# A change to a kernel

A Trainium2 kernel in raw Bass. Each change is traced through the code before it is run; then its result is given, and at the end why.

## The inputs

From the reference program:

~~~python
D_MODEL = 1024
BATCH = 1
SEQ = 256
DEPTH = 2
N_A_LAYERS = DEPTH // 2
N_B_LAYERS = DEPTH - N_A_LAYERS
N_DENSE_LAYERS = (DEPTH + 1) // 2
N_MOE_LAYERS = DEPTH // 2
N_META = 16
RG_BLOCK_WIDTH = 128
D_RNN = (4 * D_MODEL // 3) // RG_BLOCK_WIDTH * RG_BLOCK_WIDTH
N_RG_BLOCKS = D_RNN // RG_BLOCK_WIDTH
CONV_WIDTH = 4
RG_C = 8.0
N_HEADS = D_MODEL // 64
QK_NOPE = 64
QK_ROPE = 32
V_HEAD = 64
KV_LORA = D_MODEL // 4
Q_LORA = 3 * D_MODEL // 8
ROPE_THETA = 10000.0
Q_BLOCK = 128
D_FF = 3 * D_MODEL
N_EXPERTS = 8
TOP_K = 2
E_FF = 7 * D_MODEL // 2
RMS_EPS = 1e-6
kernel_name = "yoco_rglru_mla_moe_hybrid"
~~~

The reference program's inputs, by name, type and shape:

~~~text
x: float32 [1, 256, 1024]
meta_tokens: float32 [16, 1024]
a_pre_norm: float32 [1, 1024]
a_w_in: float32 [1, 1024, 2560]
a_conv_w: float32 [1, 4, 1280]
a_conv_b: float32 [1, 1280]
a_gate_a_w: float32 [1, 10, 128, 128]
a_gate_a_b: float32 [1, 1280]
a_gate_x_w: float32 [1, 10, 128, 128]
a_gate_x_b: float32 [1, 1280]
a_lambda: float32 [1, 1280]
a_w_out: float32 [1, 1280, 1024]
a_post_norm: float32 [1, 1024]
kv_norm: float32 [1024]
kv_w_dkv: float32 [1024, 288]
kv_latent_norm: float32 [256]
kv_w_ukv: float32 [256, 2048]
b_pre_norm: float32 [1, 1024]
b_w_dq: float32 [1, 1024, 384]
b_q_norm: float32 [1, 384]
b_w_uq: float32 [1, 384, 1536]
b_w_o: float32 [1, 1024, 1024]
b_post_norm: float32 [1, 1024]
f_pre_norm: float32 [1, 1024]
f_w_gate_up: float32 [1, 1024, 6144]
f_w_down: float32 [1, 3072, 1024]
f_post_norm: float32 [1, 1024]
m_pre_norm: float32 [1, 1024]
m_router_w: float32 [1, 1024, 8]
m_router_b: float32 [1, 8]
m_w_gate_up: float32 [1, 8, 1024, 7168]
m_w_down: float32 [1, 8, 3584, 1024]
m_post_norm: float32 [1, 1024]
~~~

## The kernel

This version passes the check below. Parts that the changes do not touch are left out, as marked.

~~~python
from contextlib import ExitStack
import numpy as np
import concourse.bass as bass
from concourse import mybir
ALU = mybir.AluOpType
ACT = mybir.ActivationFunctionType
F32 = mybir.dt.float32
F32R = mybir.dt.float32r
I32 = mybir.dt.int32
AX_X = mybir.AxisListType.X
P = 128
D = 1024
KD = D // P
META, SEQ = 16, 256
T = META + SEQ
TB = [(0, 128), (128, 128), (256, 16)]
RNN = 1280
RB = RNN // P
HB = RB // 2
CONV = 4
HEADS, NOPE, ROPE, VD = 16, 64, 32, 64
QK = NOPE + ROPE
LORA, QLORA = 256, 384
KL, KQ = LORA // P, QLORA // P
FF = 3072
KF = FF // P
NE, TOPK = 8, 2
EF = 3584
NT = 512
UT = EF // NT
KE = EF // P
EPS = 1e-6
CHUNK = 2048
RAW, SPLIT = 6, 3
LAG = 2
BANKS = 6
PARAM = {}
# ... lines 38 to 43 left out
NPARAM = _n
CONST = {}
# ... lines 46 to 50 left out
NCONST = _n
def chunk_plan():
    plan = [("xr", j, KD * 256) for j in range(RB // 2)]
# ... lines 54 to 61 left out
    plan += [("uq", j, KQ * 4 * QK) for j in range(4)]
    plan += [("b_out", j, KD * 256) for j in range(4)]
    return plan
PLAN = chunk_plan()
CH = {(name, j): n for n, (name, j, _) in enumerate(PLAN)}
NC0 = len(PLAN)
EC = 4 * UT + KE // 2
assert EC % RAW == 0 and EC % SPLIT == 0
def tile_plan():
    plan = [("hT", c, "V") for c in range(KD)]
    plan += [("xr", m, "A") for m in range(RB)]
    plan += [("y", 0, "A"), ("y", 1, "A")] + [(g, m, "A") for m in range(RB) for g in ("r", "i")]
    plan += [("y", m, "A") for m in range(2, RB)] + [("a_out", m, "A") for m in range(KD)]
    for j in range(KF // 2):
        plan += [("f_g", 2 * j, "A"), ("f_g", 2 * j + 1, "A"), ("f_u", 2 * j, "V"), ("f_u", 2 * j + 1, "V")]
    plan += [("f_down", m, "A") for m in range(KD)] + [("ckv", m, "A") for m in range(KL)] + [("krope", 0, "V")]
    plan += [("cq", m, "A") for m in range(KQ)]
    for half in range(2):
        plan += [("kn", 4 * half + m, "A") for m in range(4)] + [("v", (b, half), "A") for b in range(3)]
    def queries(g):
        return [("qn", 2 * g, "A"), ("qn", 2 * g + 1, "A"), ("qro", g, "V"), ("qsw", g, "V")]
    plan += queries(0)
    for h in range(HEADS):
        plan += [("s", (h, b), "V") for b in range(3)]
        if h % 4 == 1 and h // 4 < 3:
            plan += queries(h // 4 + 1)
        if h >= LAG:
            plan += [("pt", h - LAG, "A")]
        if h > LAG:
            plan += [("o", h - LAG - 1, "A")]
    for h in range(HEADS - LAG, HEADS):
        plan += [("pt", h, "A"), ("o", h - 1, "A")]
    plan += [("o", HEADS - 1, "A")]
    plan += [("b_out", m, "A") for m in range(KD)]
    return plan
TILES = tile_plan()
TN = {(name, j): n for n, (name, j, _) in enumerate(TILES)}
EMPTIED = [sum(x[2] == TILES[n][2] for x in TILES[:n + 1]) for n in range(len(TILES))]
NORMS = [("a", KD), ("ao", KD), ("f", KD), ("fo", KD), ("b", KD), ("ckv", KL), ("cq", KQ), ("bo", KD)]
NORM = {name: i for i, (name, _) in enumerate(NORMS)}
PARTS = [("a", KD), ("f", KD), ("kv", KD), ("b", KD), ("ckv", KL), ("cq", KQ), ("o", KD)]
PART = {name: sum(k for _, k in PARTS[:i]) for i, (name, _) in enumerate(PARTS)}
NORMED = PART
SCATTER = (2, 6, 10, 14, 18, 22)
GELUS = [(0, 8), (8, RB)]
RES = {"ao": 0, "fo": KD, "bo": 2 * KD}
SQ = {"a": 0, "f": KD, "b": 2 * KD, "m": 3 * KD}
def pieces(name, k, src, dst):
    if name == "dkr":
        s = src[:, 0:k * ROPE].rearrange("p (k n) -> p k n", k=k)
        d = dst[:, 0:k * 3 * ROPE].rearrange("p (k n) -> p k n", k=k)
        h = ROPE // 2
        return [(d[:, :, 0:h], s[:, :, h:ROPE]), (d[:, :, h:ROPE], s[:, :, 0:h]),
                (d[:, :, ROPE:2 * ROPE], s), (d[:, :, 2 * ROPE:3 * ROPE], s)]
    if name == "uq":
        s = src[:, 0:k * 4 * QK].rearrange("p (k h n) -> p k h n", k=k, h=4)
        d = dst[:, 0:k * 512].rearrange("p (k m) -> p k m", k=k)
        n, ro, sw = (d[:, :, a:b].rearrange("p k (h n) -> p k h n", h=4)
                     for a, b in ((0, 4 * NOPE), (4 * NOPE, 4 * QK), (4 * QK, 512)))
        h = ROPE // 2
        return [(n, s[:, :, :, 0:NOPE]), (ro, s[:, :, :, NOPE:QK]), (sw[:, :, :, 0:h], s[:, :, :, NOPE + h:QK]),
                (sw[:, :, :, h:ROPE], s[:, :, :, NOPE:NOPE + h])]
    if name == "ukv":
        out = []
        for r in range(k):
            s = src[:, r * D:(r + 1) * D].rearrange("p (h n) -> p h n", h=8)
            for part in range(2):
                d = dst[:, r * D + 512 * part:r * D + 512 * part + 512].rearrange("p (h n) -> p h n", h=8)
                out.append((d, s[:, :, 64 * part:64 * part + 64]))
        return out
    return [(dst, src)]
def yoco_kernel(nc, w, params, consts, gain_rows, x_tok, out):
    with ExitStack() as ctx:
        def sb(name, shape, dt=F32, stack=None):
            return (stack or ctx).enter_context(nc.sbuf_tensor(name, shape, dt))
        def sem(name):
            return ctx.enter_context(nc.semaphore(name))
# ... lines 139 to 141 left out
        par = sb("par", [P, NPARAM])
        con = sb("con", [P, NCONST])
        small = sb("small", [P, 256])
        banks = [ctx.enter_context(nc.psum_tensor(f"bank{i}", [P, 512], F32)) for i in range(8)]
        def pr(name, c=None):
            a, b = PARAM[name]
            return par[:, a:b] if c is None else par[:, a + c:a + c + 1]
        def cn(name):
            a, b = CONST[name]
            return con[:, a:b]
        ident, ones, eps = cn("ident"), cn("ones"), pr("eps")
        body = ExitStack()
        hT = sb("hT", [P, KD, T], stack=body)
        rstd = sb("rstd", [P, 2, T], stack=body)
        u_hi = sb("u_hi", [P, KD, T], F32R, stack=body)
        u_lo = sb("u_lo", [P, KD, T], F32R, stack=body)
        mix_sq = sb("mix_sq", [P, 2 * KD, T], stack=body)
        mix = mix_sq[:, 0:KD, :]
        sq = mix_sq[:, KD:2 * KD, :]
        with ExitStack() as ph:
            x_in = sb("x_in", [P, 3, D], stack=ph)
        with ExitStack() as ph:
            xr_gy = sb("xr_gy", [P, RB, T + CONV - 1], stack=ph)
            xc = sb("xc", [P, RB, T], stack=ph)
            xc_hi = sb("xc_hi", [P, RB, T], F32R, stack=ph)
            xc_lo = sb("xc_lo", [P, RB, T], F32R, stack=ph)
            ig = sb("ig", [P, RB, T], stack=ph)
        r_la = mix_sq[:, 0:RB, :]
        th = mix_sq[:, RB:RB + HB, :]
        with ExitStack() as ph:
            f_silu = sb("f_silu", [P, 2, T], stack=ph)
            f_h = sb("f_h", [P, 4, T], stack=ph)
            hid_hi = sb("hid_hi", [P, KF, T], F32R, stack=ph)
            hid_lo = sb("hid_lo", [P, KF, T], F32R, stack=ph)
        with ExitStack() as ph:
            qT_odd = sb("qT_odd", [QK, 4, T], stack=ph)
        with ExitStack() as ph:
# ... lines 179 to 196 left out
        SC = [(0, 128), (128, 256), (384, T)]
# ... lines 198 to 209 left out
        selT = sb("selT", [P, 3, P])
        grow = sb("grow", [P, D])
        rbias = sb("rbias", [P, NE])
        gw = sb("gw", [P, KD, NE])
        rt = sb("rt", [P, 10, 3 * NE])
        cur = sb("cur", [P, 8])
        rounds_i = sb("rounds_i", [1, 1], I32)
        landed = [sem(f"landed{i}") for i in range(RAW)]
        hi_done, lo_done = sem("hi_done"), sem("lo_done")
        in_const, in_par, in_x, in_rows = sem("in_const"), sem("in_par"), sem("in_x"), sem("in_rows")
        pe_done = sem("pe_done")
        emptied = {"A": sem("emptied_by_act"), "V": sem("emptied_by_dve")}
        dve_step = sem("dve_step")
        sq_ready, root_taken, norm_f32, act_hi, act_lo, res_scaled, res_done = (
            sem("sq_ready"), sem("root_taken"), sem("norm_f32"), sem("act_hi"), sem("act_lo"), sem("res_scaled"),
            sem("res_done"))
        conv_done, xc_hi_done, xc_lo_done = sem("conv_done"), sem("xc_hi_done"), sem("xc_lo_done")
        lam_abs, lam_exp = sem("lam_abs"), sem("lam_exp")
        loga_ready, a_ready, root_in, root_done, scan_done = (
# ... lines 229 to 243 left out
        y_done, added = sem("y_done"), sem("added")
        h_hi_done, xs_done = sem("h_hi_done"), sem("xs_done")
        pads_zeroed, mrs_done = sem("pads_zeroed"), sem("mrs_done")
        loop_step = sem("loop_step")
        fin_sum, fin_std, fin_done, out_written = (
            sem("fin_sum"), sem("fin_std"), sem("fin_done"), sem("out_written"))
        c8 = small[:, 0:RB]
        lt = [small[:, 16 * k + 16:16 * k + 16 + RB] for k in range(6)]
        smax, nbias, rsum, rcp = (small[:, 112 + 16 * k:112 + 16 * k + 9] for k in range(4))
        mss, mrs = small[:, 192:195], small[:, 208:211]
        def rows(a):
            return a.rearrange("(k p) n -> p k n", p=P)
        w_in, w_ao, w_gu, w_dn = (rows(w[n][0]) for n in ("a_w_in", "a_w_out", "f_w_gate_up", "f_w_down"))
        w_dq, w_uq, w_bo = (rows(w[n][0]) for n in ("b_w_dq", "b_w_uq", "b_w_o"))
        w_dkv, w_ukv = rows(w["kv_w_dkv"]), rows(w["kv_w_ukv"])
        ga, gx = (w[n][0].rearrange("n c d -> c n d") for n in ("a_gate_a_w", "a_gate_x_w"))
        def source(name, j):
            return {
                "xr": lambda: w_in[:, :, RNN + 256 * j:RNN + 256 * j + 256],
                "y": lambda: w_in[:, :, 256 * j:256 * j + 256],
                "ga": lambda: ga, "gx": lambda: gx,
                "a_out": lambda: w_ao[:, :, P * j:P * j + P],
                "f_gate": lambda: w_gu[:, :, 256 * j:256 * j + 256],
                "f_up": lambda: w_gu[:, :, FF + 256 * j:FF + 256 * j + 256],
                "f_down": lambda: w_dn[:, KD * (j % 3):KD * (j % 3) + KD, 256 * (j // 3):256 * (j // 3) + 256],
                "dkv": lambda: w_dkv[:, :, 0:LORA],
                "dkr": lambda: w_dkv[:, :, LORA:LORA + ROPE],
                "dq": lambda: w_dq[:, :, 256 * j:min(256 * j + 256, QLORA)],
                "ukv": lambda: w_ukv[:, :, D * j:D * j + D],
                "uq": lambda: w_uq[:, :, 4 * QK * j:4 * QK * (j + 1)],
                "b_out": lambda: w_bo[:, :, 256 * j:256 * j + 256],
            }[name]()
        def split_views(n, buf):
            name, j, cols = PLAN[n]
            k = source(name, j).shape[1]
            cols = {"dkr": KD * 3 * ROPE, "uq": KQ * 512}.get(name, cols)
            return buf[n % SPLIT][:, 0:cols].rearrange("p (k n) -> p k n", k=k)
# ... lines 281 to 283 left out
        def _(pe):
            count = [0]
            def mark(ins, *keys):
                ins.then_inc(pe_done, 1)
                count[0] += 1
                for key in keys:
                    step[key] = count[0]
            def bank_of(name, j):
                n = TN[(name, j)]
                if n >= BANKS:
                    pe.wait_ge(emptied[TILES[n - BANKS][2]], EMPTIED[n - BANKS])
                return banks[n % BANKS]
            def chunk(name, j):
                n = CH[(name, j)]
                pe.wait_ge(lo_done, n + 1)
                return split_views(n, w_hi), split_views(n, w_lo)
            def product(o, a, b, start, stop):
                nc.tensor.matmul(o, a[0], b[0], start=start, stop=False)
                nc.tensor.matmul(o, a[0], b[1], start=False, stop=False)
                return nc.tensor.matmul(o, a[1], b[0], start=False, stop=stop)
            def columns_tile(name, m, wc, c0, act, kn, width=P, *keys, need=None, ready=None):
                ps = bank_of(name, m)
                for k in range(kn):
                    if need:
                        pe.wait_ge(act_lo, PART[need] + k + 1)
                    if ready:
                        pe.wait_ge(ready, k + 1)
                    last = product(ps[0:width, 0:T], [x[:, k, c0:c0 + width] for x in wc],
                                   [x[:, k, 0:T] for x in act], k == 0, k == kn - 1)
                mark(last, ("tile", TN[(name, m)]), *keys)
            def sum_block(name, src, k):
                kn = NORMS[NORM[name]][1]
                ps = banks[6 + NORM[name] % 2]
                last = nc.tensor.matmul(ps[:, 0:T], ones, src, start=(k == 0), stop=(k == kn - 1))
                if k == kn - 1:
                    mark(last, ("sum", name))
            def sum_taken(name):
                for k in range(KD):
                    pe.wait_ge(sq_ready, SQ[name] + k + 1)
                    sum_block(name, sq[:, k, :], k)
            def sum_emptied(name, tile, m, src):
                pe.wait_ge(emptied["A"], EMPTIED[TN[(tile, m)]])
                sum_block(name, src, m)
            u = (u_hi, u_lo)
            pe.wait_ge(in_const, 16)
            pe.wait_ge(in_x, 48)
            for c in range(KD):
                ps = bank_of("hT", c)
                for b, (t0, n) in enumerate(TB):
                    last = nc.tensor.transpose(ps[:, t0:t0 + n], x_in[0:n, b, c * P:(c + 1) * P], ident[0:n, 0:n])
                mark(last, ("tile", TN[("hT", c)]))
            sum_taken("a")
            for j in range(RB // 2):
                wc = chunk("xr", j)
                for m in (2 * j, 2 * j + 1):
                    columns_tile("xr", m, wc, P * (m % 2), u, KD, P, *([("chunk", CH[("xr", j)])] if m % 2 else []),
                                 need=None if m else "a")
            for m in range(2):
                columns_tile("y", m, chunk("y", 0), P * m, u, KD, P, *([("chunk", CH[("y", 0)])] if m else []))
            wa, wx = chunk("ga", 0), chunk("gx", 0)
            for m in range(RB):
                pe.wait_ge(xc_lo_done, m + 1)
                for name, wc, key in (("r", wa, "ga"), ("i", wx, "gx")):
                    ps = bank_of(name, m)
                    last = product(ps[:, 0:T], [x[:, m, :] for x in wc], (xc_hi[:, m, :], xc_lo[:, m, :]), True, True)
                    mark(last, ("tile", TN[(name, m)]), *([("chunk", CH[(key, 0)])] if m == RB - 1 else []))
            for j in range(1, RB // 2):
                wc = chunk("y", j)
                for m in (2 * j, 2 * j + 1):
                    columns_tile("y", m, wc, P * (m % 2), u, KD, P, *([("chunk", CH[("y", j)])] if m % 2 else []))
            for m in range(KD):
                columns_tile("a_out", m, chunk("a_out", m), 0, (xc_hi, xc_lo), RB, P, ("chunk", CH[("a_out", m)]),
                             ready=None if m else z_lo)
                if m:
                    sum_emptied("ao", "a_out", m - 1, sq[:, m - 1, :])
            sum_emptied("ao", "a_out", KD - 1, sq[:, KD - 1, :])
            sum_taken("f")
            for j in range(KF // 2):
                for name, key in (("f_g", "f_gate"), ("f_u", "f_up")):
                    wc = chunk(key, j)
                    for m in (2 * j, 2 * j + 1):
                        columns_tile(name, m, wc, P * (m % 2), u, KD, P, *([("chunk", CH[(key, j)])] if m % 2 else []),
                                     need="f" if (name, m) == ("f_g", 0) else None)
            for q in range(KD // 2):
                ps = [bank_of("f_down", 2 * q + i) for i in range(2)]
                for r in range(3):
# ... lines 370 to 399 left out
            for k in range(KQ):
                sum_emptied("cq", "cq", k, sq[:, KL + k, :])
            pe.wait_ge(act_lo, PART["ckv"] + KL)
            for half in range(2):
                wc = chunk("ukv", half)
# ... lines 405 to 412 left out
            def turn_probs(h):
                pe.wait_ge(prob_done, h + 1)
                ps = bank_of("pt", h)
                p = s_sb[:, h % 3, :]
                for b, (t0, n) in enumerate(TB):
                    for kb in range(b + 1):
                        c, kn = SC[b][0] + P * kb, TB[kb][1]
                        o = (0, 144, 160)[kb] + t0
                        last = nc.tensor.transpose(ps[0:kn, o:o + n], p[0:n, c:c + kn], ident[0:n, 0:n])
                mark(last, ("tile", TN[("pt", h)]))
            def weigh(h):
                ps = bank_of("o", h)
                pe.wait_ge(emptied["A"], EMPTIED[TN[("pt", h)]])
                for kb, (t0, kn) in enumerate(TB):
                    o = (0, 144, 160)[kb] + t0
                    last = nc.tensor.matmul(ps[0:VD, t0:T], v_tok[0:kn, kb, VD * h:VD * h + VD], pT[0:kn, h % 2, o:o + T - t0],
                                            start=(kb == 0), stop=(kb == 2))
                mark(last, ("tile", TN[("o", h)]))
            pe.wait_ge(act_lo, PART["cq"] + KQ)
            def queries(g):
                wc = chunk("uq", g)
                for i, (name, m) in enumerate((("qn", 2 * g), ("qn", 2 * g + 1), ("qro", g), ("qsw", g))):
                    columns_tile(name, m, wc, P * i, (cq_hi, cq_lo), KQ, P, *([("chunk", CH[("uq", g)])] if i == 3 else []))
# ... lines 436 to 466 left out
            def token_squares(k):
                pe.wait_ge(sq_ready, SQ["m"] + k + 1)
                for b, (t0, n) in enumerate(TB):
                    last = nc.tensor.matmul(banks[6][0:n, 3 * NE + b:3 * NE + b + 1], sq[:, k, t0:t0 + n],
                                            ones[:, 0:1], start=False, stop=False)
                return last
# ... lines 473 to 496 left out
            def gather(half):
                for part, src in enumerate((h_thi, h_tlo)):
                    for b in range(3):
                        last = nc.tensor.matmul(banks[half][:, :], sel[:, b, :], src[:, b, NT * half:NT * half + NT],
                                                start=(part == 0 and b == 0), stop=(part == 1 and b == 2))
                return last
            def slot_norms():
                for b in range(3):
                    nc.tensor.matmul(banks[7][:, 1:2], sel[:, b, :].bitcast(F32), mrs[:, b:b + 1],
                                     start=(b == 0), stop=(b == 2))
            def turn_x(half):
                for f in range(4):
                    c = NT * half + P * f
                    last = nc.tensor.transpose(banks[2 + half][:, P * f:P * f + P], y_exp[:, c:c + P], ident)
                return last
            def scatter(bank, b, n):
                return nc.tensor.matmul(bank[:, :], selT[:, b, :], y_exp[:, NT * n:NT * n + NT], start=True, stop=True)
# ... lines 514 to 526 left out
                def emark(ins, *keys):
                    mark(ins, *(("e",) + key for key in keys))
                def echunk(c):
                    pe.wait_ge(lo_done, it * EC + (NC0 + c + 1))
                    s = (NC0 + c) % SPLIT
                    k = 4 if c < 4 * UT else 2
                    return [x[s][:].rearrange("p (k n) -> p k n", k=k) for x in (w_hi, w_lo)]
                pe.wait_ge(x_hi_done, it + 1)
                pe.wait_ge(x_lo_done, it + 1)
                def turn(j):
                    pe.wait_ge(eh_done, it * UT + (j + 1))
                    if j:
                        pe.wait_ge(eh_lo_done, it * UT + j)
                    for f in range(4):
                        last = nc.tensor.transpose(banks[6][:, P * f:P * f + P], e_h[:, j % 2, P * f:P * f + P], ident)
                    emark(last, ("turned", j))
# ... lines 543 to 606 left out
        def at(eng, *key):
            eng.wait_ge(pe_done, step[key if len(key) > 1 else key[0]])
        def at_tile(eng, name, j):
            at(eng, "tile", TN[(name, j)])
            return banks[TN[(name, j)] % BANKS]
        def at_expert(eng, it, *key):
            eng.wait_ge(pe_done, it * step["per_expert"] + step[("e",) + key])
        def at_last(eng, rounds, i):
            eng.wait_ge(pe_done, rounds * (NE * step["per_expert"]) + (step[("last_scattered", i)] - step["per_expert"]))
        def slot_free(eng, n):
            if n >= SPLIT:
                at(eng, "chunk", n - SPLIT)
        def slot_free_in_loop(eng, it, c):
            if c >= SPLIT:
                at_expert(eng, it, "chunk", c - SPLIT)
            else:
                eng.wait_ge(pe_done, it * step["per_expert"] + (step[("e", "chunk", EC + c - SPLIT)] - step["per_expert"]))
        @block.sync
        def _(sp):
            sp.dma_start(con[:], consts).then_inc(in_const, 16)
            for b, (t0, n) in enumerate(TB):
                sp.dma_start(x_in[0:n, b, :], x_tok[t0:t0 + n, :]).then_inc(in_x, 16)
            sp.dma_start(par[:], params).then_inc(in_par, 16)
            for n, (name, j, cols) in enumerate(PLAN):
                if n >= RAW:
                    sp.wait_ge(lo_done, n - RAW + 1)
                src = source(name, j)
                sp.dma_start(raw[n % RAW][:, 0:cols].rearrange("p (k n) -> p k n", k=src.shape[1]), src)\
                    .then_inc(landed[n % RAW], 16)
            def expert_loads(it, e, chunks=EC):
                up = w["m_w_gate_up"][0, bass.ds(e, 1)].rearrange("a (k p) n -> p (a k) n", p=P)
                dn = w["m_w_down"][0, bass.ds(e, 1)].rearrange("a (k p) n -> p (a k) n", p=P)
                for c in range(chunks):
                    slot = (NC0 + c) % RAW
                    sp.wait_ge(lo_done, it * EC + (NC0 + c - RAW + 1))
                    if c < 4 * UT:
                        j, g, kh = c // 4, c // 2 % 2, c % 2
                        src = up[:, 4 * kh:4 * kh + 4, EF * g + NT * j:EF * g + NT * j + NT]
                    else:
                        f = 2 * (c - 4 * UT)
                        src = dn[:, f:f + 2, :]
                    sp.dma_start(raw[slot][:].rearrange("p (k n) -> p k n", k=src.shape[1]), src)\
                        .then_inc(landed[slot], 16)
            with sp.Fori(0, NE) as e:
                expert_loads(e, e)
            sp.wait_ge(rounds_ready, 1)
            rounds = sp.value_load(rounds_i[0:1, 0:1], min_val=1, max_val=3)
            with sp.If(rounds > 1):
                with sp.Fori(1, rounds) as r:
                    with sp.Fori(0, NE) as e:
                        expert_loads(r * NE + e, e)
            expert_loads(rounds * NE, 0, 2)
            sp.wait_ge(fin_done, 1)
            sp.dma_start(out[0:P - META, :], y_acc[META:P, 0, :]).then_inc(out_written, 16)
            sp.wait_ge(fin_done, 2)
            sp.dma_start(out[P - META:2 * P - META, :], y_acc[:, 1, :]).then_inc(out_written, 16)
            sp.wait_ge(fin_done, 3)
            sp.dma_start(out[2 * P - META:SEQ, :], y_acc[0:META, 2, :]).then_inc(out_written, 16)
            sp.wait_ge(out_written, 48)
        @block.gpsimd
        def _(pool):
            pool.wait_ge(krope_done, 1)
            at(pool, "tile", TN[("cq", KQ - 1)])
            nc.gpsimd.tensor_copy(kT[NOPE:QK, :, :], rope_a[NOPE:QK, None, :].to_broadcast([ROPE, HEADS, T]))\
                .then_inc(krope_copied, 1)
            pool.wait_ge(res_done, RES["bo"] + 1)
            pool.dma_start(grow[:], gain_rows[0:1, 0:D].to_broadcast([P, D])).then_inc(in_rows, 16)
            pool.dma_start(rbias[:], gain_rows[0:1, D:D + NE].to_broadcast([P, NE])).then_inc(in_rows, 16)
            nc.gpsimd.memset(selT[:], 0.0).then_inc(selT_done, 1)
            nc.gpsimd.memset(y_exp[:], 0.0).then_inc(y_done, 2)
            pool.wait_ge(res_done, RES["bo"] + KD)
            nc.gpsimd.memset(y_acc[:], 0.0).then_inc(added, 1)
            nc.gpsimd.memset(h_tlo[:, 2, :].bitcast(F32), 0.0)
            at(pool, "logits")
            nc.gpsimd.memset(h_thi[:, 2, :].bitcast(F32), 0.0).then_inc(pads_zeroed, 1)
            for b, (t0, n) in enumerate(TB):
                pool.wait_ge(h_hi_done, b + 1)
                nc.gpsimd.tensor_tensor(h_tlo[0:n, b, :], h_tok[0:n, b, :], h_thi[0:n, b, :].bitcast(F32),
                                        ALU.subtract).then_inc(h_lo_done, 1)
        @block.scalar
        def _(act):
            issued = [0]
            def ahead(n):
                while issued[0] <= min(n, NC0 - 1):
                    c = issued[0]
                    name, j, cols = PLAN[c]
                    act.wait_ge(landed[c % RAW], 16 * (c // RAW + 1))
                    slot_free(act, c)
                    src, dst = raw[c % RAW][:, 0:cols], w_hi[c % SPLIT]
                    dst = dst[:, 0:cols] if name not in ("dkr", "uq") else dst[:, :]
                    for d, s in pieces(name, source(name, j).shape[1], src, dst):
                        last = nc.scalar.copy(d, s)
                    last.then_inc(hi_done, 1)
                    issued[0] += 1
            def empty(name, j, dst, func=ACT.Copy, rows=None, **kw):
                ps = at_tile(act, name, j)
                nc.scalar.activation(dst, ps[rows or slice(0, P), 0:dst.shape[-1]], func, **kw)\
                    .then_inc(emptied["A"], 1)
            def empty_squared(name, m, dst, square):
                ps = at_tile(act, name, m)
                nc.scalar.activation(dst, ps[:, 0:T], ACT.Copy)
                nc.scalar.activation(square, ps[:, 0:T], ACT.Square).then_inc(emptied["A"], 1)
            def squares(after, n):
                for k in range(KD):
                    act.wait_ge(after, n + k + 1)
                    nc.scalar.activation(sq[:, k, :], hT[:, k, :], ACT.Square).then_inc(sq_ready, 1)
            def root(name):
                i, kn = NORM[name], NORMS[NORM[name]][1]
                at(act, "sum", name)
                nc.scalar.activation(rstd[:, i % 2, :], banks[6 + i % 2][:, 0:T], ACT.Sqrt, bias=eps,
                                     scale=1.0 / (kn * P)).then_inc(root_taken, 1)
            def rounded(name, dst, src, kn):
                for k in range(kn):
                    act.wait_ge(norm_f32, NORMED[name] + k + 1)
                    nc.scalar.copy(dst[:, k, 0:T], src[:, k, :]).then_inc(act_hi, 1)
            primed = [0]
            def prime(func):
                c = 230 + primed[0]
                nc.scalar.activation(small[0:1, c:c + 1], eps[0:1, :], func)
                primed[0] += 1
            ahead(1)
            squares(emptied["V"], 0)
            ahead(2)
            act.wait_ge(in_par, 16)
            root("a")
            rounded("a", u_hi, sq, KD)
            act.wait_ge(lam_abs, 1)
            nc.scalar.activation(lt[2], lt[1], ACT.Exp, scale=-1.0).then_inc(lam_exp, 1)
            for j in range(RB // 2):
                ahead(CH[("xr", j)] + 2)
                for m in (2 * j, 2 * j + 1):
                    empty("xr", m, xr_gy[:, m, CONV - 1:])
                for m in range(2 * j - 2, 2 * j) if j else ():
                    act.wait_ge(conv_done, m + 1)
                    nc.scalar.copy(xc_hi[:, m, :], xc[:, m, :]).then_inc(xc_hi_done, 1)
            ahead(CH[("gx", 0)])
            for m in (RB - 2, RB - 1):
                act.wait_ge(conv_done, m + 1)
                nc.scalar.copy(xc_hi[:, m, :], xc[:, m, :]).then_inc(xc_hi_done, 1)
            prime(ACT.Sigmoid)
            def take_y(j):
                for m in (2 * j, 2 * j + 1):
                    empty("y", m, xr_gy[:, m, 0:T])
# ... lines 750 to 754 left out
            for half in range(2):
# ... lines 756 to 763 left out
                act.wait_ge(root_in, half + 1)
                nc.scalar.activation(th, th, ACT.Sqrt, scale=-1.0).then_inc(root_done, 1)
            ahead(CH[("y", 4)])
            take_y(3)
            for m0, m1 in GELUS:
# ... lines 769 to 771 left out
                y = xr_gy[:, m0:m1, 0:T]
                act.wait_ge(emptied["A"], EMPTIED[TN[("y", m1 - 1)]])
                nc.scalar.activation(y, y, ACT.Gelu_apprx_tanh).then_inc(gelu_done, 1)
            for m in range(RB):
# ... lines 776 to 786 left out
            def f_round(m):
                act.wait_ge(emptied["V"], EMPTIED[TN[("f_u", m)]])
                nc.scalar.copy(hid_hi[:, m, :], f_h[:, m % 4, :]).then_inc(fhi_done, 1)
            for j in range(KF // 2):
# ... lines 791 to 833 left out
            def take_queries(g):
                ahead(CH[("uq", g)])
                for m in (2 * g, 2 * g + 1):
                    ps = at_tile(act, "qn", m)
                    i = 2 * (m % 2)
                    nc.scalar.copy(qT[g % 2][0:NOPE, i, :], ps[0:NOPE, 0:T])
                    nc.scalar.copy(qT[g % 2][0:NOPE, i + 1, :], ps[NOPE:P, 0:T]).then_inc(emptied["A"], 1)
# ... lines 841 to 876 left out
            def split(it, c, free):
                slot = (NC0 + c) % RAW
                act.wait_ge(landed[slot], it * (16 * EC // RAW) + 16 * ((NC0 + c) // RAW + 1))
                free()
                nc.scalar.copy(w_hi[(NC0 + c) % SPLIT][:], raw[slot][:]).then_inc(hi_done, 1)
# ... lines 882 to 895 left out
            def take_slots(half):
                nc.scalar.copy(y_exp[:, NT * half:NT * half + NT], banks[half][:, :]).then_inc(xs_done, 1)
            def take_x():
                for k in range(KD):
                    last = nc.scalar.activation(x_hi[:, k, :], banks[2 + k // 4][:, P * (k % 4):P * (k % 4) + P], ACT.Copy,
                                                scale=pr("m_pre", k))
                last.then_inc(x_hi_done, 1)
# ... lines 903 to 953 left out
            act.wait_ge(fin_std, 1)
            nc.scalar.activation(mrs, mss, ACT.Sqrt, bias=eps, scale=1.0 / D).then_inc(fin_std, 1)
        @block.vector
        def _(dve):
            issued = [0]
            steps = [0]
            def link(ins):
                ins.then_inc(dve_step, 1)
                steps[0] += 1
                dve.wait_ge(dve_step, steps[0])
            def ahead(n):
                while issued[0] <= min(n, NC0 - 1):
                    c = issued[0]
                    name, j, cols = PLAN[c]
                    dve.wait_ge(hi_done, c + 1)
                    k = source(name, j).shape[1]
                    full = name in ("dkr", "uq")
                    src, hi, lo = raw[c % RAW][:, 0:cols], w_hi[c % SPLIT][:], w_lo[c % SPLIT][:]
                    if not full:
                        hi, lo = hi[:, 0:cols], lo[:, 0:cols]
                    for (d, s), (h, _) in zip(pieces(name, k, src, lo), pieces(name, k, src, hi.bitcast(F32))):
                        last = nc.vector.tensor_tensor(d, s, h, ALU.subtract)
                    last.then_inc(lo_done, 1)
                    issued[0] += 1
            def reciprocal_of_root(name):
                i = NORM[name]
                dve.wait_ge(root_taken, i + 1)
                link(nc.vector.reciprocal(rstd[:, i % 2, :], rstd[:, i % 2, :]))
                return rstd[:, i % 2, :]
            def scaled(dst, src, gain, k, r):
                return nc.vector.scalar_tensor_tensor(out=dst[:, k, :], in0=src[:, k, :], scalar=pr(gain, k),
                                                      in1=r, op0=ALU.mult, op1=ALU.mult)
            def normalise(parts, r):
                blocks = [(p, k) for p in parts for k in range(p[6])]
                for i in range(len(blocks) + 2):
                    if i < len(blocks):
                        (name, lo, hi, dst, src, gain, _), k = blocks[i]
                        scaled(dst, src, gain, k, r).then_inc(norm_f32, 1)
                    if i >= 2:
                        (name, lo, hi, dst, src, gain, _), k = blocks[i - 2]
                        dve.wait_ge(act_hi, PART[name] + k + 1)
                        nc.vector.tensor_tensor(lo[:, k, 0:T], dst[:, k, :], hi[:, k, 0:T].bitcast(F32),
                                                ALU.subtract).then_inc(act_lo, 1)
            def residual(name, gain):
                r = reciprocal_of_root(name)
                for k in range(KD + 1):
                    if k < KD:
                        scaled(mix, mix, gain, k, r).then_inc(res_scaled, 1)
                    if k:
                        dve.wait_ge(res_scaled, RES[name] + k)
                        nc.vector.tensor_tensor(hT[:, k - 1, :], hT[:, k - 1, :], mix[:, k - 1, :], ALU.add)\
                            .then_inc(res_done, 1)
                dve.wait_ge(res_done, RES[name] + KD)
            link(nc.vector.memset(small[:], 0.0))
            link(nc.vector.memset(rsum, 1.0))
            for c in range(KD):
                ps = at_tile(dve, "hT", c)
                nc.vector.tensor_copy(hT[:, c, :], ps[:, 0:T]).then_inc(emptied["V"], 1)
            link(nc.vector.memset(xr_gy[:, :, 0:CONV - 1], 0.0))
            ahead(1)
            dve.wait_ge(in_par, 16)
            link(nc.vector.tensor_scalar(lt[0], pr("lam"), -1.0, None, ALU.mult))
            nc.vector.tensor_tensor(lt[1], pr("lam"), lt[0], ALU.max).then_inc(lam_abs, 1)
            normalise([("a", u_lo, u_hi, sq, hT, "a_pre", KD)], reciprocal_of_root("a"))
            ahead(2)
            def softplus():
                dve.wait_ge(lam_exp, 1)
                link(nc.vector.tensor_scalar(lt[3], lt[2], 2.0, None, ALU.add))
                link(nc.vector.reciprocal(lt[3], lt[3]))
                link(nc.vector.tensor_tensor(lt[3], lt[2], lt[3], ALU.mult))
                link(nc.vector.tensor_tensor(lt[4], lt[3], lt[3], ALU.mult))
                link(nc.vector.tensor_scalar(lt[5], lt[4], 1.0 / 19, None, ALU.mult))
                for d in (17, 15, 13, 11, 9, 7, 5, 3):
                    link(nc.vector.scalar_tensor_tensor(out=lt[5], in0=lt[5], scalar=1.0 / d, in1=lt[4],
                                                        op0=ALU.add, op1=ALU.mult))
                link(nc.vector.scalar_tensor_tensor(out=lt[5], in0=lt[5], scalar=1.0, in1=lt[3],
                                                    op0=ALU.add, op1=ALU.mult))
                link(nc.vector.tensor_scalar(lt[0], lt[0], 0.0, None, ALU.max))
                link(nc.vector.scalar_tensor_tensor(out=c8, in0=lt[5], scalar=2.0, in1=lt[0],
                                                    op0=ALU.mult, op1=ALU.add))
                link(nc.vector.tensor_scalar(c8, c8, -8.0, None, ALU.mult))
            def conv(m):
                dve.wait_ge(emptied["A"], EMPTIED[TN[("xr", m)]])
                link(nc.vector.tensor_scalar(xc[:, m, :], xr_gy[:, m, 0:T], pr("conv_w", m), pr("conv_b", m),
                                             ALU.mult, ALU.add))
                for k in range(1, CONV):
                    ins = nc.vector.scalar_tensor_tensor(out=xc[:, m, :], in0=xr_gy[:, m, k:k + T],
                                                         scalar=pr("conv_w", RB * k + m), in1=xc[:, m, :],
                                                         op0=ALU.mult, op1=ALU.add)
                    if k < CONV - 1:
                        link(ins)
                ins.then_inc(conv_done, 1)
            def conv_low(m):
                dve.wait_ge(xc_hi_done, m + 1)
                nc.vector.tensor_tensor(xc_lo[:, m, :], xc[:, m, :], xc_hi[:, m, :].bitcast(F32), ALU.subtract)\
                    .then_inc(xc_lo_done, 1)
# ... lines 1050 to 1061 left out
            for half in range(2):
                hs = slice(half * HB, half * HB + HB)
                dve.wait_ge(emptied["A"], EMPTIED[TN[("i", half * HB + HB - 1)]])
                nc.vector.tensor_tensor(r_la[:, hs, :], r_la[:, hs, :], c8[:, hs, None].to_broadcast([P, HB, T]),
                                        ALU.mult).then_inc(loga_ready, 1)
# ... lines 1067 to 1098 left out
            def f_low(m):
                dve.wait_ge(fhi_done, m + 1)
                nc.vector.tensor_tensor(hid_lo[:, m, :], f_h[:, m % 4, :], hid_hi[:, m, :].bitcast(F32), ALU.subtract)\
                    .then_inc(flo_done, 1)
# ... lines 1103 to 1144 left out
            def rotate_queries(g):
                ahead(CH[("uq", g)])
                ps = at_tile(dve, "qro", g)
                nc.vector.tensor_tensor(rope_a[:, :], ps[:, 0:T], cn("cos"), ALU.mult).then_inc(emptied["V"], 1)
                ps = at_tile(dve, "qsw", g)
                nc.vector.tensor_tensor(rope_b[:, :], ps[:, 0:T], cn("sin"), ALU.mult).then_inc(emptied["V"], 1)
                dve.wait_ge(emptied["V"], EMPTIED[TN[("qsw", g)]])
                link(nc.vector.tensor_tensor(rope_a[:, :], rope_a[:, :], rope_b[:, :], ALU.add))
                for i in range(4):
                    last = nc.vector.tensor_copy(qT[g % 2][NOPE:QK, i, :], rope_a[ROPE * i:ROPE * i + ROPE, :])
                last.then_inc(qrope_done, 1)
# ... lines 1156 to 1193 left out
            def split(it, c):
                dve.wait_ge(hi_done, it * EC + (NC0 + c + 1))
                s = (NC0 + c) % SPLIT
                nc.vector.tensor_tensor(w_lo[s][:], raw[(NC0 + c) % RAW][:], w_hi[s][:].bitcast(F32), ALU.subtract)\
                    .then_inc(lo_done, 1)
# ... lines 1199 to 1201 left out
            def v3(x):
                return x.rearrange("p (b e) -> p b e", b=3)
            def wide(x):
                return x[:, :, None].to_broadcast([P, 3, NE])
# ... lines 1206 to 1271 left out
            def take_x(n):
                dve.wait_ge(x_hi_done, n)
                nc.vector.tensor_copy(cur[:, 7:8], banks[7][:, 1:2])
                for k in range(KD):
                    last = nc.vector.scalar_tensor_tensor(
                        out=x_lo[:, k, :], in0=banks[2 + k // 4][:, P * (k % 4):P * (k % 4) + P], scalar=pr("m_pre", k),
                        in1=x_hi[:, k, :].bitcast(F32), op0=ALU.mult, op1=ALU.subtract)
                last.then_inc(x_lo_done, 1)
# ... lines 1280 to 1284 left out
            LINKS = 2
            def expert(it, e):
                done = [0]
                def elink(ins):
                    ins.then_inc(loop_step, 1)
                    done[0] += 1
                    dve.wait_ge(loop_step, it * LINKS + done[0])
# ... lines 1292 to 1341 left out
_WEIGHTS = ["a_w_in", "a_gate_a_w", "a_gate_x_w", "a_w_out", "kv_w_dkv", "kv_w_ukv", "b_w_dq", "b_w_uq", "b_w_o",
            "f_w_gate_up", "f_w_down", "m_w_gate_up", "m_w_down"]
_VECTORS = {"a_pre": "a_pre_norm", "conv_b": "a_conv_b", "ga_b": "a_gate_a_b", "gx_b": "a_gate_x_b",
# ... lines 1345 to 1347 left out
def shape_constants():
    c = np.zeros((P, NCONST), np.float32)
    def put(name, x):
        c[:, CONST[name][0]:CONST[name][1]] = x
# ... lines 1352 to 1356 left out
    put("expert", np.tile(np.arange(NE) + NE, 3)[None, :])
    for b, (t0, n) in enumerate(TB):
# ... lines 1359 to 1365 left out
    put("cos", np.tile(cos, (P // half, 1)))
    put("sin", np.tile(np.concatenate([-sin, sin]), (P // ROPE, 1)))
    return c
def kernel(**inputs):
# ... lines 1370 to 1372 left out
    params = np.zeros((P, NPARAM), np.float32)
    def put(name, v):
        params[:, PARAM[name][0]:PARAM[name][1]] = v
# ... lines 1376 to 1386 left out
    aps = {n: nc.dram_tensor(f"in_{n}", a.shape, F32, kind="ExternalInput").ap() for n, a in arrays.items()}
    out = nc.dram_tensor("out_0", (SEQ, D), F32, kind="ExternalOutput").ap()
# ... lines 1389 to 1392 left out
~~~

## The check

Each version is built for the chip and then run in the instruction-level simulator with its race detector on. The run must end, and the outputs must be finite and agree with the reference within bounds. A version can fail by a data race, a semaphore race, a deadlock, NaN or inf, wrong values, a read of memory that it has not written, or a refusal by the build. The simulator fills memory that was never written with NaN and refuses most reads of bytes that still belong to an earlier tile.

## Change 1, to the kernel above

~~~diff
--- before.py
+++ after.py
@@ -68,8 +68,11 @@
 EC = 4 * UT + KE // 2
 assert EC % RAW == 0 and EC % SPLIT == 0
 def tile_plan():
-    plan = [("hT", c, "V") for c in range(KD)]
-    plan += [("xr", m, "A") for m in range(RB)]
+    plan = [("uT", c, "L") for c in range(KD)]
+    for j in range(RB // 2):
+        plan += [("xr", 2 * j, "A"), ("xr", 2 * j + 1, "A")]
+        if j:
+            plan += [("hT", 2 * j - 2, "A"), ("hT", 2 * j - 1, "A")]
     plan += [("y", 0, "A"), ("y", 1, "A")] + [(g, m, "A") for m in range(RB) for g in ("r", "i")]
     plan += [("y", m, "A") for m in range(2, RB)] + [("a_out", m, "A") for m in range(KD)]
     for j in range(KF // 2):
@@ -101,11 +104,11 @@
 NORM = {name: i for i, (name, _) in enumerate(NORMS)}
 PARTS = [("a", KD), ("f", KD), ("kv", KD), ("b", KD), ("ckv", KL), ("cq", KQ), ("o", KD)]
 PART = {name: sum(k for _, k in PARTS[:i]) for i, (name, _) in enumerate(PARTS)}
-NORMED = PART
+NORMED = {name: n - KD for name, n in PART.items()}
 SCATTER = (2, 6, 10, 14, 18, 22)
 GELUS = [(0, 8), (8, RB)]
 RES = {"ao": 0, "fo": KD, "bo": 2 * KD}
-SQ = {"a": 0, "f": KD, "b": 2 * KD, "m": 3 * KD}
+SQ = {"f": 0, "b": KD, "m": 2 * KD}
 def pieces(name, k, src, dst):
     if name == "dkr":
         s = src[:, 0:k * ROPE].rearrange("p (k n) -> p k n", k=k)
@@ -159,13 +162,14 @@
         mix = mix_sq[:, 0:KD, :]
         sq = mix_sq[:, KD:2 * KD, :]
         with ExitStack() as ph:
-            x_in = sb("x_in", [P, 3, D], stack=ph)
+            x_norm = sb("x_norm", [P, 3, D], stack=ph)
         with ExitStack() as ph:
             xr_gy = sb("xr_gy", [P, RB, T + CONV - 1], stack=ph)
             xc = sb("xc", [P, RB, T], stack=ph)
             xc_hi = sb("xc_hi", [P, RB, T], F32R, stack=ph)
             xc_lo = sb("xc_lo", [P, RB, T], F32R, stack=ph)
             ig = sb("ig", [P, RB, T], stack=ph)
+        x_in = mix_sq.rearrange("p k n -> p (k n)")[:, 0:3 * D].rearrange("p (b n) -> p b n", b=3)
         r_la = mix_sq[:, 0:RB, :]
         th = mix_sq[:, RB:RB + HB, :]
         with ExitStack() as ph:
@@ -216,7 +220,9 @@
         rounds_i = sb("rounds_i", [1, 1], I32)
         landed = [sem(f"landed{i}") for i in range(RAW)]
         hi_done, lo_done = sem("hi_done"), sem("lo_done")
-        in_const, in_par, in_x, in_rows = sem("in_const"), sem("in_par"), sem("in_x"), sem("in_rows")
+        in_const, in_par, in_rows, in_ident = sem("in_const"), sem("in_par"), sem("in_rows"), sem("in_ident")
+        in_x = [sem(f"in_x{b}") for b in range(3)]
+        x_sum, x_root, x_scaled = sem("x_sum"), sem("x_root"), [sem(f"x_scaled{b}") for b in range(3)]
         pe_done = sem("pe_done")
         emptied = {"A": sem("emptied_by_act"), "V": sem("emptied_by_dve")}
         dve_step = sem("dve_step")
@@ -250,6 +256,8 @@
         c8 = small[:, 0:RB]
         lt = [small[:, 16 * k + 16:16 * k + 16 + RB] for k in range(6)]
         smax, nbias, rsum, rcp = (small[:, 112 + 16 * k:112 + 16 * k + 9] for k in range(4))
+        x_ss, x_rs = small[:, 196:199], small[:, 200:203]
+        x_zeroed = sem("x_zeroed")
         mss, mrs = small[:, 192:195], small[:, 208:211]
         def rows(a):
             return a.rearrange("(k p) n -> p k n", p=P)
@@ -290,7 +298,9 @@
                     step[key] = count[0]
             def bank_of(name, j):
                 n = TN[(name, j)]
-                if n >= BANKS:
+                if n >= BANKS and TILES[n - BANKS][2] == "L":
+                    pe.wait_ge(act_lo, EMPTIED[n - BANKS])
+                elif n >= BANKS:
                     pe.wait_ge(emptied[TILES[n - BANKS][2]], EMPTIED[n - BANKS])
                 return banks[n % BANKS]
             def chunk(name, j):
@@ -325,19 +335,23 @@
                 pe.wait_ge(emptied["A"], EMPTIED[TN[(tile, m)]])
                 sum_block(name, src, m)
             u = (u_hi, u_lo)
-            pe.wait_ge(in_const, 16)
-            pe.wait_ge(in_x, 48)
+            def turn_tokens(name, src, c):
+                ps = bank_of(name, c)
+                for b, (t0, n) in enumerate(TB):
+                    last = nc.tensor.transpose(ps[:, t0:t0 + n], src[0:n, b, c * P:(c + 1) * P], ident[0:n, 0:n])
+                mark(last, ("tile", TN[(name, c)]))
+            pe.wait_ge(in_ident, 16)
+            for b in range(3):
+                pe.wait_ge(x_scaled[b], 1)
             for c in range(KD):
-                ps = bank_of("hT", c)
-                for b, (t0, n) in enumerate(TB):
-                    last = nc.tensor.transpose(ps[:, t0:t0 + n], x_in[0:n, b, c * P:(c + 1) * P], ident[0:n, 0:n])
-                mark(last, ("tile", TN[("hT", c)]))
-            sum_taken("a")
+                turn_tokens("uT", x_norm, c)
             for j in range(RB // 2):
                 wc = chunk("xr", j)
                 for m in (2 * j, 2 * j + 1):
                     columns_tile("xr", m, wc, P * (m % 2), u, KD, P, *([("chunk", CH[("xr", j)])] if m % 2 else []),
                                  need=None if m else "a")
+                for c in (2 * j - 2, 2 * j - 1) if j else ():
+                    turn_tokens("hT", x_in, c)
             for m in range(2):
                 columns_tile("y", m, chunk("y", 0), P * m, u, KD, P, *([("chunk", CH[("y", 0)])] if m else []))
             wa, wx = chunk("ga", 0), chunk("gx", 0)
@@ -357,6 +371,7 @@
                 if m:
                     sum_emptied("ao", "a_out", m - 1, sq[:, m - 1, :])
             sum_emptied("ao", "a_out", KD - 1, sq[:, KD - 1, :])
+            pe.wait_ge(in_const, 16)
             sum_taken("f")
             for j in range(KF // 2):
                 for name, key in (("f_g", "f_gate"), ("f_u", "f_up")):
@@ -623,11 +638,13 @@
                 eng.wait_ge(pe_done, it * step["per_expert"] + (step[("e", "chunk", EC + c - SPLIT)] - step["per_expert"]))
         @block.sync
         def _(sp):
-            sp.dma_start(con[:], consts).then_inc(in_const, 16)
             for b, (t0, n) in enumerate(TB):
-                sp.dma_start(x_in[0:n, b, :], x_tok[t0:t0 + n, :]).then_inc(in_x, 16)
+                sp.dma_start(x_in[0:n, b, :], x_tok[t0:t0 + n, :]).then_inc(in_x[b], 16)
+            sp.dma_start(con[:, 0:2 * P], consts[:, 0:2 * P]).then_inc(in_ident, 16)
             sp.dma_start(par[:], params).then_inc(in_par, 16)
             for n, (name, j, cols) in enumerate(PLAN):
+                if n == RAW:
+                    sp.dma_start(con[:, 2 * P:], consts[:, 2 * P:]).then_inc(in_const, 16)
                 if n >= RAW:
                     sp.wait_ge(lo_done, n - RAW + 1)
                 src = source(name, j)
@@ -724,18 +741,31 @@
                 c = 230 + primed[0]
                 nc.scalar.activation(small[0:1, c:c + 1], eps[0:1, :], func)
                 primed[0] += 1
-            ahead(1)
-            squares(emptied["V"], 0)
+            prime(ACT.Sqrt)
+            act.wait_ge(x_zeroed, 1)
+            for b in (0, 2):
+                n = TB[b][1]
+                act.wait_ge(in_x[b], 16)
+                nc.scalar.activation(x_norm[0:n, b, :], x_in[0:n, b, :], ACT.Square, accum_out=x_ss[0:n, b:b + 1])\
+                    .then_inc(x_sum, 1)
+            act.wait_ge(in_par, 16)
+            act.wait_ge(x_sum, 3)
+            nc.scalar.activation(x_rs, x_ss, ACT.Sqrt, bias=eps, scale=1.0 / D).then_inc(x_root, 1)
+            act.wait_ge(x_root, 2)
+            nc.scalar.activation(x_norm[:, 1, :], x_in[:, 1, :], ACT.Copy, scale=x_rs[:, 1:2]).then_inc(x_scaled[1], 1)
+            ahead(0)
+            for c in range(KD):
+                ps = at_tile(act, "uT", c)
+                nc.scalar.activation(u_hi[:, c, :], ps[:, 0:T], ACT.Copy, scale=pr("a_pre", c)).then_inc(act_hi, 1)
             ahead(2)
-            act.wait_ge(in_par, 16)
-            root("a")
-            rounded("a", u_hi, sq, KD)
             act.wait_ge(lam_abs, 1)
             nc.scalar.activation(lt[2], lt[1], ACT.Exp, scale=-1.0).then_inc(lam_exp, 1)
             for j in range(RB // 2):
                 ahead(CH[("xr", j)] + 2)
                 for m in (2 * j, 2 * j + 1):
                     empty("xr", m, xr_gy[:, m, CONV - 1:])
+                for c in (2 * j - 2, 2 * j - 1) if j else ():
+                    empty("hT", c, hT[:, c, :])
                 for m in range(2 * j - 2, 2 * j) if j else ():
                     act.wait_ge(conv_done, m + 1)
                     nc.scalar.copy(xc_hi[:, m, :], xc[:, m, :]).then_inc(xc_hi_done, 1)
@@ -1006,15 +1036,28 @@
                 dve.wait_ge(res_done, RES[name] + KD)
             link(nc.vector.memset(small[:], 0.0))
             link(nc.vector.memset(rsum, 1.0))
+            nc.vector.memset(x_ss, 1.0).then_inc(x_zeroed, 1)
+            dve.wait_ge(in_x[1], 16)
+            nc.vector.tensor_tensor_reduce(x_norm[:, 1, :], x_in[:, 1, :], x_in[:, 1, :], 1.0, 0.0, ALU.mult, ALU.add,
+                                           x_ss[:, 1:2]).then_inc(x_sum, 1)
+            dve.wait_ge(x_root, 1)
+            nc.vector.reciprocal(x_rs, x_rs).then_inc(x_root, 1)
+            dve.wait_ge(x_root, 2)
+            for b in (0, 2):
+                n = TB[b][1]
+                nc.vector.tensor_scalar(x_norm[0:n, b, :], x_in[0:n, b, :], x_rs[0:n, b:b + 1], None, ALU.mult)\
+                    .then_inc(x_scaled[b], 1)
+            ahead(0)
             for c in range(KD):
-                ps = at_tile(dve, "hT", c)
-                nc.vector.tensor_copy(hT[:, c, :], ps[:, 0:T]).then_inc(emptied["V"], 1)
+                ps = at_tile(dve, "uT", c)
+                dve.wait_ge(act_hi, c + 1)
+                nc.vector.scalar_tensor_tensor(out=u_lo[:, c, :], in0=ps[:, 0:T], scalar=pr("a_pre", c),
+                                               in1=u_hi[:, c, :].bitcast(F32), op0=ALU.mult, op1=ALU.subtract)                    .then_inc(act_lo, 1)
             link(nc.vector.memset(xr_gy[:, :, 0:CONV - 1], 0.0))
             ahead(1)
             dve.wait_ge(in_par, 16)
             link(nc.vector.tensor_scalar(lt[0], pr("lam"), -1.0, None, ALU.mult))
             nc.vector.tensor_tensor(lt[1], pr("lam"), lt[0], ALU.max).then_inc(lam_abs, 1)
-            normalise([("a", u_lo, u_hi, sq, hT, "a_pre", KD)], reciprocal_of_root("a"))
             ahead(2)
             def softplus():
                 dve.wait_ge(lam_exp, 1)
~~~

### Trace

1. The hunks in order.
 - Tile plan: eight "uT" tiles tagged "L", with "hT" tagged "A" and interleaved with "xr".
 - `NORMED` is shifted by KD, and `SQ` loses "a".
 - `x_norm` takes the old place of `x_in`; `x_in` becomes a view of `mix_sq`.
 - New semaphores `in_ident`, `in_x[b]`, `x_sum`, `x_root`, `x_scaled[b]`, `x_zeroed`; new columns `x_ss` 196:199 and `x_rs` 200:203 of `small`.
 - PE: `bank_of` gets an "L" branch, `turn_tokens` is added, `sum_taken("a")` goes, and the `in_const` wait moves before `sum_taken("f")`.
 - SP: x first, then the constants in two parts.
 - ACT: `prime(ACT.Sqrt)` comes first, then token sums, root and scaling; `squares`, `root("a")` and `rounded("a")` go.
 - DVE: `x_ss` memset, reduce, reciprocal, scaling and `u_lo` straight from PSUM; `normalise` of "a" goes.

2. Tile plan and banks. uT takes n = 0..7. xr 0 and 1 are n = 8, 9; xr 2, 3 are 10, 11; hT 0, 1 are 12, 13; hT 6, 7 are 24, 25. PE issues the same order: for j = 1 it does xr 2, 3, then `turn_tokens("hT", x_in, c)` for 0, 1, and for j = 4 it does 6, 7. ACT empties xr then hT in that order, so the "A" counts hold. uT 6 uses bank 0 after `act_lo` >= EMPTIED[0] = 1. That increment follows DVE's read, which itself waited `act_hi` >= c + 1 after ACT's read. The two readers of each bank are thus ordered, and the bank is free on reuse.

3. `mix_sq` overlay. It holds 16*272 = 4352 words, and `x_in` takes the first 3072. Does `r_la` (words 0:2720) or a square overwrite `x_in` while hT is still being turned? The gate matmuls that feed `r_la` are issued after the last hT transposes, and the skill page on TensorE states that matmuls complete in program order. A wait on a gate tile's `pe_done` therefore covers the transposes. This closes for gate-derived writes; the exact emptying of "r" is left out.

4. `x_norm` shares a phase region with `xr_gy` and its companions. DVE's memset of the `xr_gy` pads comes after `at_tile(dve, "uT", 7)`, and ACT's writes come after its own uT 7 wait. The transposes out of `x_norm` have finished by then.

5. Token norm. `x_ss` is set to 1.0 and `x_zeroed` rises to 1. ACT then sums blocks 0 and 2 and DVE sums block 1, so `x_sum` reaches 3 only when all three are in. ACT writes `x_rs` and `x_root` becomes 1; DVE's reciprocal makes it 2; both engines wait 2 before using `x_rs`. The overwrite of `x_norm` block 1 by ACT follows DVE's reduce through `x_sum` 3, and blocks 0 and 2 are covered by the same chain. Rows 16..127 of `x_ss` column 2 hold 1.0, so the root is finite there. The memset of `x_ss` and the reduce's write of column 1 are on one engine with a wait only on `in_x[1]` between; this pair is left open.

6. The first ACT instruction: `prime(ACT.Sqrt)`. With `primed[0]` = 0 it is `nc.scalar.activation(small[0:1, 230:231], eps[0:1, :], func)`. Who writes its operands, and what orders them?
 - `eps` is `pr("eps")`, a column of `par`. Its only printed writer is `sp.dma_start(par[:], params).then_inc(in_par, 16)`, and `act.wait_ge(in_par, 16)` stands several instructions later.
 - `small` column 230 lies inside `link(nc.vector.memset(small[:], 0.0))`, DVE's first instruction. ACT's first wait that covers that memset is `act.wait_ge(x_zeroed, 1)`, which stands after the prime.
 
 In the code before, primes came after ACT had waited `in_par` and `lam_abs`, so both were covered. Now two pairs have no order: ACT's read of `par` against the DMA's write, and ACT's write of `small[0, 230]` against DVE's memset. The engines run independently, as the Trainium skill's overview says, with semaphores alone ordering them. The prime has no wait at all, so neither pair can be closed by an earlier line. This is a finding on every schedule. The read may also be of memory not yet written, since the DMA cannot have landed when ACT starts at once.

7. Removed blocks and their counts. `norm_f32` loses KD increments, matched by `NORMED`; `sq_ready` loses KD, matched by `SQ`; `act_hi` and `act_lo` still get KD for "a". What of `root_taken`? The removed `root("a")` incremented it once. `NORMS` still begins with ("a", KD), so "ao" has index 1, and `reciprocal_of_root` still does `dve.wait_ge(root_taken, i + 1)`, which is 2 for "ao". The printed increment is in `root` alone, and the new root uses `x_root`. ACT's `root("ao")` makes it 1.

8. Can a later root supply the second increment? The next norm is "f", whose squares need `hT` after the "ao" residual, which DVE cannot run until that wait passes. On the printed lines DVE stops there for ever, and PE and ACT behind it. Part of the code there is left out, but no printed line increments `root_taken` otherwise. This second fault comes much later than step 6.

9. Constants. `ident` is read after `in_ident`, assuming it lies in columns 0:256, which the left-out table decides. `ones` is first used in `sum_emptied("ao", ...)`, before the new `pe.wait_ge(in_const, 16)`. If `ones` lies in 0:256, as the two-tile width 2*P suggests, `in_ident` covers it. The split DMA at n == RAW is reached once.

10. Operands of the new instructions. DVE's `u_lo` takes one PSUM and one SBUF tensor with a [P, 1] scalar, which the PSUM page allows. No partition mismatch shows.

11. Weighing. Two faults stand, besides the pair left open in step 5. The unguarded prime races with the memset of `small` and with the load of `par` in the first instructions, on any schedule. The `root_taken` count hangs the kernel at the "ao" residual, later. The race is met first; a read of the unwritten `eps` is a near alternative for the same line. The forecast is a data race at the first prime.

Verdict before the run: it fails with a data race (chance of passing: 4 in 100).

### Result

The version failed with a data race.

~~~text
RaceCondition: Single-core race (core 0)
WRITE(small) without proper synchronization with prior op WRITE(small) which is DVE instruction #1, but this WRITE is only synchronized with DVE instructions through #0.
Prior Instruction I-7110 : DVE Memset out=[dt.float32@small_set:[[256, 128], [1, 256]]] mode=Const constant=0  update:S[dve_step]++1
Current Instruction I-5720 : ACT Activation out=[dt.float32@small_set+230:[[256, 1], [1, 1]]] in=[dt.float32@par_set+149:[[214, 1], [1, 1]], 0, 1, 0] func=ActivationFunctionType.Sqrt 
~~~

## Trying a fix

Step 6 found it: ACT's I-5720 writes `small_set+230` unordered with DVE's memset I-7110 and reads `par_set+149` before any `in_par` wait. The prime needs `x_zeroed` and a zeroed input. Step 7's missing `root_taken` increment and step 5's unlinked `x_ss` writes are mended too.

~~~diff
--- before.py
+++ after.py
@@ -738,10 +738,10 @@
                     nc.scalar.copy(dst[:, k, 0:T], src[:, k, :]).then_inc(act_hi, 1)
             primed = [0]
-            def prime(func):
+            def prime(func, src=None):
                 c = 230 + primed[0]
-                nc.scalar.activation(small[0:1, c:c + 1], eps[0:1, :], func)
+                nc.scalar.activation(small[0:1, c:c + 1], eps[0:1, :] if src is None else src, func)
                 primed[0] += 1
-            prime(ACT.Sqrt)
             act.wait_ge(x_zeroed, 1)
+            prime(ACT.Sqrt, small[0:1, 230:231])
             for b in (0, 2):
                 n = TB[b][1]
@@ -751,6 +751,6 @@
             act.wait_ge(in_par, 16)
             act.wait_ge(x_sum, 3)
-            nc.scalar.activation(x_rs, x_ss, ACT.Sqrt, bias=eps, scale=1.0 / D).then_inc(x_root, 1)
-            act.wait_ge(x_root, 2)
+            nc.scalar.activation(x_rs, x_ss, ACT.Sqrt, bias=eps, scale=1.0 / D).then_inc(root_taken, 1)
+            act.wait_ge(x_root, 1)
             nc.scalar.activation(x_norm[:, 1, :], x_in[:, 1, :], ACT.Copy, scale=x_rs[:, 1:2]).then_inc(x_scaled[1], 1)
             ahead(0)
@@ -1038,10 +1038,11 @@
             link(nc.vector.memset(rsum, 1.0))
             nc.vector.memset(x_ss, 1.0).then_inc(x_zeroed, 1)
+            dve.wait_ge(x_zeroed, 1)
             dve.wait_ge(in_x[1], 16)
             nc.vector.tensor_tensor_reduce(x_norm[:, 1, :], x_in[:, 1, :], x_in[:, 1, :], 1.0, 0.0, ALU.mult, ALU.add,
                                            x_ss[:, 1:2]).then_inc(x_sum, 1)
+            dve.wait_ge(root_taken, 1)
+            nc.vector.reciprocal(x_rs, x_rs).then_inc(x_root, 1)
             dve.wait_ge(x_root, 1)
-            nc.vector.reciprocal(x_rs, x_rs).then_inc(x_root, 1)
-            dve.wait_ge(x_root, 2)
             for b in (0, 2):
                 n = TB[b][1]
~~~

The `x_zeroed` wait covers the linked memset, and the prime then reads only its own zeroed word. The token root again gives `root_taken` its first count, so "ao" reaches 2 and left-out waits keep their numbers; `x_root` now counts only the reciprocal. The `x_ss` writes are ordered. The remaining risk is a hidden fault in left-out lines, such as a use of the `mix_sq` overlay or of the constants; a pass is more likely than not. Chance of passing: 77 in 100.

The patched version passed the check.

The pass confirms that the patched version is free of the reported race and runs past "ao"; it was not run on a chip. It cures the fault. No run tested the `root_taken` hunks or the new `x_zeroed` wait on DVE alone. The prime gives up its place ahead of DVE's first memsets. Waiting for `in_par` as well as `x_zeroed` before the prime and keeping `eps` as input would also do, but would hold the prime for that load; so the input has to be written and ordered, not zeroed.

## Why change 1 failed

The rule comes from the Trainium skill's architecture overview: engines run independently and only semaphores order them.

The second fault follows from the count on the printed lines: a wait for `i + 1` needs one increment from each entry of `NORMS` up to its own, so either the norm that replaces "a" still increments `root_taken` once or the later thresholds must be lowered by one.

On a chip this pair looks harmless: no printed line reads column 230, and the prime's result is discarded (not run).

The trace in hindsight. Step 6 decided it: it named the unordered pair that the run then reported.

Steps 7 and 8 named a second fault, read from the printed lines with some code near "ao" left out. The failing run stopped earlier, so it was not shown there; the patched version does not have it, since the token root now increments `root_taken`.

Step 5 left the `x_ss` memset and reduce pair open; the patched version adds `dve.wait_ge(x_zeroed, 1)` between them. The Trainium skill's VectorE page warns of a same-engine read after a write; this pair is two writes, and no run shows whether the wait was needed. Step 9 rested on left-out column positions; the later pass supports its guess about `ident` and `ones`.

To carry over. When a warm-up instruction is moved to the front of an engine's stream, check that waits covering its scratch output's initial memset and its input's load precede it. When a norm step is replaced, recount the semaphores whose later thresholds come from its index.
